# Feed-forward stage: more seven-product weight pairs, result folding through accumulating DMAs, SiLU gating moved into the side work, mixer-only constants moved to the mixer pool

A Trainium2 kernel in Tile, reviewed for correctness before it was run.

## The reference

~~~python
import math
import jax, jax.numpy as jnp
from jax import lax
import numpy as np
D_MODEL = 2048
BATCH = 1
SEQ = 256
DEPTH = 1
MIX_WIDTH = D_MODEL
HG_WIDTH = MIX_WIDTH // 2
DA_WIDTH = MIX_WIDTH - HG_WIDTH
HG_HEADS = 8
HG_DK = HG_WIDTH // HG_HEADS
HG_DV = HG_WIDTH // HG_HEADS
HG_CHUNK = 64
DA_HEADS = 8
DA_DV = DA_WIDTH // DA_HEADS
DA_DH = DA_DV // 2
Q_BLOCK = 128
D_FF = -(-8 * D_MODEL // (3 * 256)) * 256
EPS = 1e-6
LB_FLOOR = 1e-30
LB_CEIL = 1.0 - 1e-6
SPLIT_WIDTHS = [HG_WIDTH] * 5 + [DA_WIDTH] * 3
W_IN_COLS = sum(SPLIT_WIDTHS)
kernel_name = 'hybrid_hgrn2_diffattn_encoder'
def rmsnorm(x, w):
    xf = x.astype(jnp.float32)
    var = jnp.mean(xf * xf, axis=-1, keepdims=True)
    return (xf * lax.rsqrt(var + EPS)).astype(x.dtype) * w
def alibi_slopes(n):
    return jnp.asarray([2.0 ** (-8.0 * (i + 1) / n) for i in range(n)], dtype=jnp.float32)
def log_forget(z, lb):
    lb = jnp.clip(lb, 0.0, LB_CEIL)
    return jnp.logaddexp(jnp.log(jnp.maximum(lb, LB_FLOOR)),
                         jnp.log1p(-lb) + jax.nn.log_sigmoid(z))
def gla_chunk_scan(q, k, v, log_f):
    b, h, s, dk = q.shape
    dv = v.shape[-1]
    nc = s // HG_CHUNK
    def to_chunks(t):
        return jnp.moveaxis(t.reshape(b, h, nc, HG_CHUNK, t.shape[-1]), 2, 0)
    tri = jnp.tril(jnp.ones((HG_CHUNK, HG_CHUNK), dtype=bool))[:, :, None]
    def step(state, inp):
        qc, kc, vc, gc = inp
        a = jnp.cumsum(gc, axis=2)
        o_inter = jnp.einsum('bhtd,bhde->bhte', qc * jnp.exp(a), state)
        diff = a[:, :, :, None, :] - a[:, :, None, :, :]
        decay = jnp.where(tri, jnp.exp(jnp.minimum(diff, 0.0)), 0.0)
        scores = jnp.einsum('bhtd,bhsd,bhtsd->bhts', qc, kc, decay)
        o_intra = jnp.einsum('bhts,bhse->bhte', scores, vc)
        a_last = a[:, :, -1:, :]
        state = (jnp.exp(a_last)[:, :, 0, :, None] * state
                 + jnp.einsum('bhsd,bhse->bhde', kc * jnp.exp(a_last - a), vc))
        return state, o_inter + o_intra
    init = jnp.zeros((b, h, dk, dv), dtype=q.dtype)
    _, o = lax.scan(step, init, (to_chunks(q), to_chunks(k), to_chunks(v), to_chunks(log_f)))
    return jnp.moveaxis(o, 0, 2).reshape(b, h, s, dv)
def hgrn2_mixer(q, zf_fwd, zf_bwd, v, g, lb_fwd, lb_bwd, onorm_w):
    bsz, slen = q.shape[0], q.shape[1]
    def heads(t):
        return jnp.transpose(t.reshape(bsz, slen, HG_HEADS, -1).astype(jnp.float32), (0, 2, 1, 3))
    qh, vh = heads(q), heads(v)
    def one_direction(zf, lb, flip):
        lf = log_forget(heads(zf), lb.reshape(HG_HEADS, 1, HG_DK))
        kh = -jnp.expm1(lf)
        args = (qh, kh, vh, lf)
        if flip:
            args = tuple(jnp.flip(t, axis=2) for t in args)
        o = gla_chunk_scan(*args)
        return jnp.flip(o, axis=2) if flip else o
    o = one_direction(zf_fwd, lb_fwd, False) + one_direction(zf_bwd, lb_bwd, True)
    o = jnp.transpose(o, (0, 2, 1, 3))
    o = rmsnorm(o, onorm_w) * jax.nn.silu(g.reshape(o.shape).astype(jnp.float32))
    return o.reshape(bsz, slen, HG_WIDTH)
def diff_attention(q, k, v, qn_w, kn_w, lam, lam_init, subln_w):
    bsz, slen = q.shape[0], q.shape[1]
    q = rmsnorm(q.reshape(bsz, slen, DA_HEADS, 2, DA_DH), qn_w) * (DA_DH ** -0.5)
    k = rmsnorm(k.reshape(bsz, slen, DA_HEADS, 2, DA_DH), kn_w)
    v = v.reshape(bsz, slen, DA_HEADS, DA_DV)
    slopes = alibi_slopes(DA_HEADS)
    nb = slen // Q_BLOCK
    q_blocks = jnp.moveaxis(q.reshape(bsz, nb, Q_BLOCK, DA_HEADS, 2, DA_DH), 1, 0)
    starts = jnp.arange(nb, dtype=jnp.int32) * Q_BLOCK
    pos_k = jnp.arange(slen, dtype=jnp.int32)
    def block(args):
        q_blk, start = args
        s = jnp.einsum('bthmd,bshmd->bhmts', q_blk, k).astype(jnp.float32)
        pos_q = start + jnp.arange(Q_BLOCK, dtype=jnp.int32)
        dist = jnp.abs(pos_q[:, None] - pos_k[None, :]).astype(jnp.float32)
        s = s - slopes[None, :, None, None, None] * dist
        p = jax.nn.softmax(s, axis=-1)
        attn = p[:, :, 0] - lam * p[:, :, 1]
        return jnp.einsum('bhts,bshe->bthe', attn.astype(v.dtype), v)
    o = lax.map(block, (q_blocks, starts))
    o = jnp.moveaxis(o, 0, 1).reshape(bsz, slen, DA_HEADS, DA_DV)
    o = rmsnorm(o, subln_w) * (1.0 - lam_init)
    return o.reshape(bsz, slen, DA_WIDTH)
def setup_inputs(seed: int = 0) -> dict:
    key = jax.random.key(seed)
    ks = jax.random.split(key, 16)
    f32 = jnp.float32
    def nrm(k, shape, scale):
        return jax.random.normal(k, shape, dtype=f32) * scale
    return {
        'x': nrm(ks[0], (BATCH, SEQ, D_MODEL), 1.0),
        'norm_mix_w': 1.0 + nrm(ks[1], (DEPTH, D_MODEL), 0.02),
        'w_in': nrm(ks[2], (DEPTH, D_MODEL, W_IN_COLS), D_MODEL ** -0.5),
        'hg_lb_logits': 1.0 + nrm(ks[3], (2, DEPTH, HG_WIDTH), 0.1),
        'hg_onorm_w': 1.0 + nrm(ks[4], (DEPTH, HG_DV), 0.02),
        'da_qnorm_w': 1.0 + nrm(ks[5], (DEPTH, DA_DH), 0.02),
        'da_knorm_w': 1.0 + nrm(ks[6], (DEPTH, DA_DH), 0.02),
        'da_lambda': nrm(ks[7], (DEPTH, 4, DA_DH), 0.1),
        'da_subln_w': 1.0 + nrm(ks[8], (DEPTH, DA_DV), 0.02),
        'w_out': nrm(ks[9], (DEPTH, MIX_WIDTH, D_MODEL), MIX_WIDTH ** -0.5),
        'norm_ffn_w': 1.0 + nrm(ks[10], (DEPTH, D_MODEL), 0.02),
        'w_gate': nrm(ks[11], (DEPTH, D_MODEL, D_FF), D_MODEL ** -0.5),
        'w_up': nrm(ks[12], (DEPTH, D_MODEL, D_FF), D_MODEL ** -0.5),
        'w_down': nrm(ks[13], (DEPTH, D_FF, D_MODEL), D_FF ** -0.5),
    }
def reference(x, norm_mix_w, w_in, hg_lb_logits, hg_onorm_w, da_qnorm_w, da_knorm_w,
              da_lambda, da_subln_w, w_out, norm_ffn_w, w_gate, w_up, w_down):
    p_lb = jax.nn.softmax(hg_lb_logits.astype(jnp.float32), axis=1)
    lower_bounds = jnp.cumsum(p_lb, axis=1) - p_lb[:, :1]
    split_idx = list(np.cumsum(SPLIT_WIDTHS)[:-1].tolist())
    for l in range(DEPTH):
        h = rmsnorm(x, norm_mix_w[l])
        proj = jnp.einsum('bsd,dc->bsc', h, w_in[l])
        hq, hf_f, hf_b, hi, hg, dq, dk, dv = jnp.split(proj, split_idx, axis=-1)
        o_hg = hgrn2_mixer(hq, hf_f, hf_b, hi, hg,
                           lower_bounds[0, l], lower_bounds[1, l], hg_onorm_w[l])
        lam_p = da_lambda[l].astype(jnp.float32)
        lam_init = 0.8 - 0.6 * math.exp(-0.3 * l)
        lam = (jnp.exp(jnp.sum(lam_p[0] * lam_p[1])) - jnp.exp(jnp.sum(lam_p[2] * lam_p[3]))
               + lam_init)
        o_da = diff_attention(dq, dk, dv, da_qnorm_w[l], da_knorm_w[l], lam, lam_init,
                              da_subln_w[l])
        mixed = jnp.concatenate([o_hg.astype(x.dtype), o_da.astype(x.dtype)], axis=-1)
        x = x + jnp.einsum('bsc,cd->bsd', mixed, w_out[l])
        h = rmsnorm(x, norm_ffn_w[l])
        u = jax.nn.silu(jnp.einsum('bsd,df->bsf', h, w_gate[l])) * jnp.einsum('bsd,df->bsf', h, w_up[l])
        x = x + jnp.einsum('bsf,fd->bsd', u, w_down[l])
    return x
_drawn_inputs = setup_inputs
def setup_inputs(seed=0):
    import zlib
    import numpy as np
    out = dict(_drawn_inputs(seed))
    spreads = {}
    factors = {'hg_onorm_w': 7.329,
     'da_qnorm_w': 5.378,
     'da_knorm_w': 5.414,
     'da_subln_w': 5.376,
     'norm_ffn_w': 4.564}
    for name, (base, spread) in spreads.items():
        noise = np.random.default_rng([zlib.crc32(name.encode()), seed]).standard_normal(out[name].shape)
        drawn = base * np.exp(spread * noise) if base else spread * noise
        out[name] = __import__('jax').numpy.asarray(drawn.astype(out[name].dtype))
    for name, factor in factors.items():
        out[name] = (out[name] * factor).astype(out[name].dtype)
    return out
~~~

## The kernel before

This version passed the check below.

Parts that the change does not touch are left out, as marked.

~~~python
import math
from collections import deque
from contextlib import ExitStack
import numpy as np
import concourse.bass as bass
import concourse.tile as tile
from concourse import mybir
from concourse.masks import make_identity
from concourse._compat import with_exitstack
F32 = mybir.dt.float32
F32R = mybir.dt.float32r
BF16 = mybir.dt.bfloat16
U8 = mybir.dt.uint8
AF = mybir.ActivationFunctionType
ALU = mybir.AluOpType
AX = mybir.AxisListType
PSUM = bass.MemoryType.PSUM
P = 128
SEQ = 256
TT = SEQ // P
NC = 512
HPC = NC // P
KG = 4
DH = 64
Q = 32
NQ = P // Q
EPS = 1e-6
WARMUP, X_AT = 13, 30
X_CUTS = [2, 2]
KU = 2
RAW_BUFS, HL_BUFS, HAT_BUFS = 5, 3, 5
HL_MORE = 2
PHASES = 2
S_UP = (2, 4)
S_DOWN = ((1, 3, 5, 7), (1, 3, 5))
EVERY_IN, EVERY_OUT, EVERY_FFN, WIDTH = 1, 1, 2, 2
LB_FLOOR = 1e-30
LB_CEIL = 1.0 - 1e-6
LEVELS = [1, 2, 4, 8, 16, 32, 64]
LAM_INIT = 0.8 - 0.6 * math.exp(-0.3 * 0)
def sub_ap(t, off, dims):
    a = t[:] if not isinstance(t, bass.AP) else t
    return bass.AP(a.tensor, a.offset + off, [list(a.ap[0])] + [list(d) for d in dims])
@with_exitstack
def encoder_layer(ctx: ExitStack, tc: tile.TileContext, xT, xr, w_in, w_out, w_gate, w_up, w_down,
                  nmix_w, params,
                  dist, masks, out):
    nc = tc.nc
    NK = xT.shape[1]
    D = NK * P
    NCH_IN = w_in.shape[0]
    G = NCH_IN // 8
    NH = G * HPC
    NCH_D = w_out.shape[0]
    NF = w_gate.shape[0]
    NKF = NF * HPC
    NKG = NK // KG
    DEPTH = (params.shape[1] - NK - 4 - 4 * DH) // (2 * NH)
    const = ctx.enter_context(tc.tile_pool(name="const", bufs=1))
    wpool = ctx.enter_context(tc.tile_pool(name="wpool", bufs=4))
    big = ctx.enter_context(tc.tile_pool(name="big", bufs=1))
    small = ctx.enter_context(tc.tile_pool(name="small", bufs=4))
    mixctx = ctx.enter_context(ExitStack())
    mixp = mixctx.enter_context(tc.tile_pool(name="mixp", bufs=1))
    work = mixctx.enter_context(tc.tile_pool(name="work", bufs=2))
    dram = ctx.enter_context(tc.tile_pool(name="dram", bufs=4, space=bass.MemoryType.DRAM))
    ps_mm = ctx.enter_context(tc.tile_pool(name="ps_mm", bufs=3, space=PSUM))
    ps_tp = ctx.enter_context(tc.tile_pool(name="ps_tp", bufs=2, space=PSUM))
    ps_sc = ctx.enter_context(tc.tile_pool(name="ps_sc", bufs=3, space=PSUM))
    class Stream:
# ... lines 71 to 76 left out
        def load(self, upto):
            while self.nl <= min(upto, len(self.srcs) - 1):
                raw = wpool.tile([P, KU, NC], F32, tag="raw", name="raw", bufs=RAW_BUFS)
# ... lines 80 to 83 left out
        def hl_tiles(self):
# ... lines 85 to 89 left out
            return (pool.tile([P, KU, NC], F32R, tag=t + n, name=t, bufs=HL_MORE if n else HL_BUFS)
                    for t in ("whi", "wlo"))
        def split(self, upto):
            while self.ns <= min(upto, len(self.items) - 1):
                kind, *us = self.items[self.ns]
                self.load(max(us))
                hi, lo = self.hl_tiles()
                with tc.high_priority():
                    tt = nc.vector.tensor_tensor
                    if kind == "unit":
# ... lines 100 to 112 left out
                    for k in cuts:
                        nc.scalar.copy(out=hi[:, k, :], in_=raw[:, k, :])
                        self.last_split = tt(out=lo[:, k, :], in0=raw[:, k, :], in1=hi[:, k, :].bitcast(F32),
                                             op=ALU.subtract)
                self.parts[self.ns] = (hi, lo)
                self.ns += 1
        def next(self):
            i = self.at
            self.at += 1
            ahead = HL_BUFS - 2 + (HL_MORE if self.more is not None else 0)
            j = min(i + ahead, len(self.items) - 1)
            if self.items[i][0] == "unit" and self.more is None:
                self.load(self.items[j][1] + RAW_BUFS)
            self.split(j)
            if self.more is not None:
                nxt = self.items[j + 1:j + 4]
                self.load(min([min(it[1:]) for it in nxt], default=len(self.srcs)) + RAW_BUFS - 1)
            return self.parts.pop(i)
    def halves(src):
        return [src[:, i * KU:(i + 1) * KU, :] for i in range(KG // KU)]
    nmw = const.tile([P, NK], F32, name="nmw")
    nc.scalar.dma_start(out=nmw, in_=nmix_w)
    h_hi = big.tile([P, NK, SEQ], F32R, tag="hhi", name="h_hi")
    h_lo = big.tile([P, NK, SEQ], F32R, tag="hlo", name="h_lo")
    xsb = big.tile([P, TT, D], F32, tag="x", name="xsb")
# ... lines 138 to 146 left out
    for c in range(NCH_D):
        for kg in range(len(KO1) // KG):
            srcs += halves(w_out[c, kg])
    for c in range(NCH_D):
        srcs += halves(w_out[c, len(KO1) // KG])
    items = [("unit", u) for u in range(len(srcs))]
    def pair_plan(pick, n, s):
        steps = []
        def unit(c, i):
            srcs.append(pick(c, i))
            return len(srcs) - 1
        for i in range(max(s) + 1):
            if i in s:
                u, v = unit(0, i), unit(1, i)
                items.extend((("unit", u), ("last", v), ("first sums", u, v), ("second sums", u, v)))
                steps.append(("seven", i))
            else:
                for c in range(2):
                    items.append(("unit", unit(c, i)))
                    steps.append(("plain", i, c))
        for c in range(2):
            for i in range(max(s) + 1, n):
                items.append(("unit", unit(c, i)))
                steps.append(("plain", i, c))
        return steps
    def half(src, i):
        return halves(src[i // 2])[i % 2]
    phases, up_plan, down_plan = [], {}, {}
    for ph in range(PHASES):
        f0, f1 = -(-NF * ph // PHASES), -(-NF * (ph + 1) // PHASES)
        phases.append(range(f0, f1))
        for f in phases[ph]:
            up_plan[f] = pair_plan(lambda c, i: half((w_gate, w_up)[c][f], i), NK // 2, S_UP)
        for cp in range(NCH_D // 2):
            down_plan[ph, cp] = pair_plan(lambda c, i: half(w_down[2 * cp + c], 2 * f0 + i),
                                          2 * (f1 - f0), S_DOWN[ph])
    stream = Stream(srcs, items)
    warm = work.tile([P, NC], BF16, tag="junk", name="warm", bufs=1)
    nc.vector.memset(warm, 0.0)
    wps = ps_tp.tile([P, NC], F32, tag="tp", name="wps")
    for _ in range(WARMUP):
        nc.tensor.matmul(out=wps, lhsT=warm[:, :P], rhs=warm, start=True, stop=True)
    def split_x(xt, k0, n):
        for k in range(n):
            kk = k0 + k
            nc.scalar.activation(out=h_hi[:, kk, :], in_=xt[:, kk % KG, :], func=AF.Copy, scale=nmw[:, kk:kk + 1])
            nc.vector.scalar_tensor_tensor(out=h_lo[:, kk, :], in0=xt[:, kk % KG, :], scalar=nmw[:, kk:kk + 1],
                                           in1=h_hi[:, kk, :].bitcast(F32), op0=ALU.mult, op1=ALU.subtract)
    k0 = 0
    for n in X_CUTS + [KG] * (NKG - 1):
        if k0 % KG == 0:
            xt = work.tile([P, KG, SEQ], F32, tag="zs", name="xt", bufs=2)
        nc.sync.dma_start(out=xt[:, k0 % KG:k0 % KG + n, :], in_=xT[:, k0:k0 + n, :])
        k0 += n
        upto = min(-(-k0 // KU) - 1, RAW_BUFS - 1)
        stream.load(upto)
        split_x(xt, k0 - n, n)
        if upto < HL_BUFS:
            stream.split(upto)
    ident = const.tile([P, P], F32, name="ident")
    make_identity(nc, ident)
    nhalf = const.tile([P, 8], F32, name="nhalf")
    nc.gpsimd.memset(nhalf, -0.5)
    dist_sb = const.tile([P, TT, SEQ], F32, name="dist_sb")
    masks_sb = const.tile([P, len(LEVELS), P], U8, name="masks_sb")
    vec = const.tile([P, params.shape[1]], F32, name="vec")
    nfw = vec[:, 0:NK]
    onw, qnw, kn1, slw = (vec[:, NK + i:NK + i + 1] for i in range(4))
    nlb = 2 * NH * DEPTH
    lbx = vec[:, NK + 4:NK + 4 + nlb].rearrange("p (a h l) -> p a h l", a=2, l=DEPTH)
    lq4 = vec[:, NK + 4 + nlb:].rearrange("p (a b d) -> p a b d", a=2, b=2)
    knw = const.tile([P, 2], F32, name="knw")
    lprod = const.tile([P, 2, DH], F32, name="lprod")
    lsum = const.tile([P, 2], F32, name="lsum")
    lexp = const.tile([P, 2], F32, name="lexp")
    lamv = const.tile([P, TT, 2], F32, name="lamv")
    lbm = const.tile([P, 2, NH], F32, name="lbm")
    lb = const.tile([P, 2, NH], F32, name="lb")
    lbf = const.tile([P, 2, NH], F32, name="lbf")
    oml = const.tile([P, 2, NH], F32, name="oml")
    lbd = const.tile([P, 2, NH], F32, name="lbd")
    ssq1 = const.tile([P, TT, NCH_D], F32, name="ssq1")
    rstd1 = const.tile([P, TT], F32, name="rstd1")
    def rsqrt_mean(ss, n, cols, name):
        v = small.tile([P, cols], F32, tag=f"v{cols}", name=name + "_v")
        nc.vector.tensor_scalar(out=v, in0=ss, scalar1=1.0 / n, scalar2=EPS, op0=ALU.mult, op1=ALU.add)
        r = small.tile([P, cols], F32, tag=f"r{cols}", name=name)
        nc.gpsimd.tensor_tensor(out=r, in0=v, in1=nhalf[:, :cols], op=ALU.pow)
        return r
    def token_rstd(ssq, r):
        tot = small.tile([P, TT], F32, tag="tot", name="tot")
        nc.vector.tensor_reduce(out=tot, in_=ssq, axis=AX.X, op=ALU.add)
        nc.vector.tensor_scalar(out=tot, in0=tot, scalar1=1.0 / D, scalar2=EPS, op0=ALU.mult, op1=ALU.add)
        nc.gpsimd.tensor_tensor(out=r, in0=tot, in1=nhalf[:, :TT], op=ALU.pow)
    def later(out, in_):
        with tc.issue_after(stream.last_load.ins):
            nc.sync.dma_start(out=out, in_=in_)
    def setup():
        for _ in range(X_AT):
            yield
        for c in range(NCH_D):
            cs = slice(c * NC, (c + 1) * NC)
            later(xsb[:, :, cs], xr[:, :, cs])
            for tt in range(TT):
                junk = work.tile([P, NC], F32, tag="junk", name="junk", bufs=1)
                nc.scalar.activation(out=junk, in_=xsb[:, tt, cs], func=AF.Square, accum_out=ssq1[:, tt, c:c + 1])
            yield
            yield
# ... lines 255 to 257 left out
        later(vec, params)
        later(dist_sb, dist)
        yield
        masks_f = work.tile([P, len(LEVELS), P], F32, tag="pk", name="masks_f")
        later(masks_f, masks)
        nc.gpsimd.tensor_copy(out=masks_sb, in_=masks_f)
        yield
        nc.vector.memset(knw, 0.0)
        for m in range(2):
            nc.vector.tensor_copy(out=knw[m * DH:(m + 1) * DH, m:m + 1], in_=kn1[m * DH:(m + 1) * DH, :])
        nc.vector.tensor_scalar(out=qnw, in0=qnw, scalar1=DH ** -0.5, scalar2=None, op0=ALU.mult)
        nc.vector.tensor_scalar(out=slw, in0=slw, scalar1=1.0 - LAM_INIT, scalar2=None, op0=ALU.mult)
        nc.vector.tensor_tensor(out=lprod, in0=lq4[:, :, 0, :], in1=lq4[:, :, 1, :], op=ALU.mult)
        nc.vector.tensor_reduce(out=lsum, in_=lprod, axis=AX.X, op=ALU.add)
        nc.scalar.activation(out=lexp, in_=lsum, func=AF.Exp)
        nc.vector.memset(lamv, 1.0)
        for tt in range(TT):
# ... lines 275 to 280 left out
        nc.vector.tensor_tensor(out=lbx, in0=lbx, in1=over_depth, op=ALU.subtract)
        nc.scalar.activation(out=lbx, in_=lbx, func=AF.Exp)
        nc.vector.tensor_reduce(out=lbm, in_=lbx, axis=AX.X, op=ALU.add)
        nc.vector.reciprocal(out=lbm, in_=lbm)
        nc.vector.tensor_tensor(out=lbx, in0=lbx, in1=over_depth, op=ALU.mult)
        nc.vector.tensor_tensor(out=lb, in0=lbx[:, :, :, 0], in1=lbx[:, :, :, 0], op=ALU.subtract)
        nc.vector.tensor_scalar(out=lb, in0=lb, scalar1=0.0, scalar2=LB_CEIL, op0=ALU.max, op1=ALU.min)
        nc.vector.tensor_scalar(out=lbf, in0=lb, scalar1=LB_FLOOR, scalar2=None, op0=ALU.max)
        nc.vector.tensor_scalar(out=oml, in0=lb, scalar1=-1.0, scalar2=1.0, op0=ALU.mult, op1=ALU.add)
        nc.vector.tensor_tensor(out=lbd, in0=lb, in1=lbf, op=ALU.subtract)
        yield
    kept = {}
    side = deque([setup()])
    turn = [0]
    def pump():
        while side:
            i = turn[0] % min(WIDTH, len(side))
            turn[0] = i + 1
            try:
                next(side[i])
                return
            except StopIteration:
                del side[i]
                turn[0] = i
    def drain():
        while side:
            pump()
    def product(a_hi, a_lo, ks, accs, every):
        nu = len(ks) // KU
        slot = 0
        for i in range(nu):
            whi, wlo = stream.next()
            for tt in range(TT):
                acc = accs[tt]
# ... lines 315 to 326 left out
    def new_accs(other=False):
        pool, tag = (ps_sc, "sc") if other else (ps_mm, "mm")
        return [pool.tile([P, NC], F32, tag=tag, name="acc") for _ in range(TT)]
    m_hi = mixp.tile([P, 2 * NH, SEQ], F32R, name="m_hi")
    m_lo = mixp.tile([P, 2 * NH, SEQ], F32R, name="m_lo")
    def settle(n):
        u = stream.at
        for _ in range(2 * HPC * n):
            yield
            if stream.at >= u + n:
                break
    def regroup(dst, src, tmp, far=3):
        for tt in range(TT):
            with tc.issue_after(stream.last_split.ins):
                nc.vector.transpose(out=tmp[:, :, :, tt, :],
                                    in_=src[:, tt, :].rearrange("p (k b c) -> p b k c", b=NQ, c=Q))
            yield
        via = dram.tile([P, NQ, HPC * TT * Q], F32, tag="via", name="via")
        for q in range(NQ):
            later(via[:, q, :].rearrange("(b c) r -> c b r", c=Q),
                  tmp[q * Q:(q + 1) * Q].rearrange("c b k t i -> c b (k t i)"))
        yield from settle(2)
        later(dst.rearrange("p q k t i -> p (q k t i)"), via.rearrange("p q r -> p (q r)"))
        yield from settle(far)
    def put_mixed(src, head, w):
        tp = ps_tp.tile([P, NC], F32, tag="tp", name="tpo")
        for tt in range(TT):
            nc.tensor.transpose(out=tp[:, tt * P:(tt + 1) * P], in_=src[:, tt, :], identity=ident)
        nc.scalar.activation(out=m_hi[:, head, :], in_=tp[:, :SEQ], func=AF.Copy, scale=w)
        nc.vector.scalar_tensor_tensor(out=m_lo[:, head, :], in0=tp[:, :SEQ], scalar=w,
                                       in1=m_hi[:, head, :].bitcast(F32), op0=ALU.mult, op1=ALU.subtract)
    def head_of(z, hl):
        return z[:, :, hl, :, :].rearrange("p q t i -> p t q i")
    def quarters(a):
        return a.rearrange("p (t q i) -> p t q i", q=NQ, i=Q)
    def gla_head(g, hl):
# ... lines 363 to 367 left out
        pk = work.tile([P, 4, SEQ], F32, tag="pk", name="pk")
        tt6 = work.tile([P, 6, SEQ], F32, tag="six", name="t6")
        t1 = tt6[:, 0:3, :]
        t2 = tt6[:, 3:6, :]
        ks = work.tile([P, SEQ], F32, tag="ks", name="ks")
        st = work.tile([P, TT, SEQ], F32, tag="st", name="st")
        for d, z in enumerate((zf, zb)):
            with tc.issue_after(stream.last_split.ins):
                nc.scalar.activation(out=quarters(t1[:, d, :]), in_=head_of(z, hl), func=AF.Sigmoid)
                nc.scalar.activation(out=quarters(pk[:, 2 + d, :]), in_=head_of(z, hl), func=AF.Sigmoid, scale=-1.0)
        yield
        for d in range(2):
            nc.scalar.activation(out=t1[:, d, :], in_=t1[:, d, :], func=AF.Identity, scale=oml[:, d, head:head + 1],
                                 bias=lbf[:, d, head:head + 1])
            nc.scalar.activation(out=pk[:, 2 + d, :], in_=pk[:, 2 + d, :], func=AF.Identity,
                                 scale=oml[:, d, head:head + 1], bias=lbd[:, d, head:head + 1])
        nc.gpsimd.tensor_copy(out=t1[:, 2, :], in_=t1[:, 0, :])
        yield
        nc.vector.tensor_tensor(out=ks, in0=pk[:, 2, :], in1=pk[:, 3, :], op=ALU.add)
        for d in range(2):
            nc.vector.tensor_tensor(out=quarters(pk[:, d, :]), in0=head_of(zq, hl), in1=quarters(t1[:, 1 + d, :]),
                                    op=ALU.mult)
        yield
        stf = st.rearrange("p j t -> p (j t)")
        sdiag = sub_ap(st, 0, [[SEQ + P, TT], [1, P]])
        tot = {"t": t1, "base": 0, "n": SEQ, "next": 0}
        def operands(m):
            hat = work.tile([P, 2, SEQ], F32, tag="hat", name="hat", bufs=HAT_BUFS)
            nb = SEQ // (2 * m)
            nc.scalar.copy(out=sub_ap(hat, 0, [[SEQ, 2], [2 * m, nb], [m, 2], [1, m]]),
                           in_=sub_ap(pk, 0, [[2 * SEQ, 2], [2 * m, nb], [SEQ + m, 2], [1, m]]))
            tcur, tbase, tn = tot["t"], tot["base"], tot["n"]
            for base, tb in ((2 * SEQ, 0), (0, tn)):
                ap = sub_ap(pk, base, [[2 * m, nb], [SEQ + m, 2], [1, m]])
                tap = sub_ap(tcur, tbase + tb + 1, [[2, nb], [tn - 1, 2], [0, m]])
                nc.vector.tensor_tensor(out=ap, in0=ap, in1=tap, op=ALU.mult)
            if m < LEVELS[-1]:
                nc.vector.tensor_tensor(out=sub_ap(t2, tot["next"], [[tn // 2, 3], [1, tn // 2]]),
# ... lines 406 to 415 left out
        for pair in ((None, 0), (1, 2), (3, 4), (5, 6)):
            hats = [None if li is None else operands(LEVELS[li]) for li in pair]
            yield
            sc = ps_sc.tile([P, 2, TT, P], F32, tag="sc", name="sc")
# ... lines 420 to 431 left out
        sc = ps_sc.tile([P, TT, P], F32, tag="sc", name="sc")
# ... lines 433 to 439 left out
        o = ps_sc.tile([P, TT, P], F32, tag="sc", name="og")
# ... lines 441 to 445 left out
        ss = small.tile([P, TT], F32, tag="ss", name="ss")
        osb = work.tile([P, TT, P], F32, tag="osb", name="osb")
# ... lines 448 to 460 left out
    def att_head(g, hl):
# ... lines 462 to 466 left out
        qk = work.tile([P, 6, SEQ], F32R, tag="six", name="qk")
# ... lines 468 to 479 left out
        st = work.tile([P, TT, SEQ], F32, tag="st", name="at")
        sums = small.tile([P, TT, 2], F32, tag="sums", name="sums")
        pr = work.tile([P, TT, 2, SEQ], F32, tag="pk", name="pr")
        for tt in range(TT):
            sc = ps_sc.tile([P, 2, SEQ], F32, tag="sc", name="sca")
# ... lines 485 to 493 left out
            nmax = small.tile([P, 2], F32, tag="nmax", name="nmax")
# ... lines 495 to 499 left out
        rr = small.tile([P, TT, 2], F32, tag="rr", name="rr")
# ... lines 501 to 503 left out
        for tt in range(TT):
# ... lines 505 to 508 left out
            tpa = ps_tp.tile([P, TT, P], F32, tag="tp", name="tpa")
# ... lines 510 to 516 left out
        o = ps_sc.tile([P, TT, P], F32, tag="sc", name="oa")
# ... lines 518 to 522 left out
        ss = small.tile([P, TT], F32, tag="ss", name="ssa")
        osb = work.tile([P, TT, P], F32, tag="osb", name="osba")
        for tt in range(TT):
            nc.scalar.activation(out=osb[:, tt, :], in_=o[:, tt, :], func=AF.Square, accum_out=ss[:, tt:tt + 1])
        r = rsqrt_mean(ss, P, TT, "ratt")
        yield
        for tt in range(TT):
            nc.scalar.activation(out=osb[:, tt, :], in_=o[:, tt, :], func=AF.Copy, scale=r[:, tt:tt + 1])
        yield
        put_mixed(osb, NH + head, slw[:, 0:1])
        yield
    def evac_in(kind, g, accs):
        if kind in (0, 1, 2, 5, 6):
            t = work.tile([P, TT, NC], F32, tag="zs", name=f"z{kind}", bufs=2)
        elif kind in (3, 7):
            t = work.tile([P, TT, NC], F32, tag="v", name="v")
        else:
            t = work.tile([P, TT, NC], F32, tag="sg", name="sg", bufs=1)
        for tt in range(TT):
            rs = rstd1[:, tt:tt + 1]
            if kind == 4:
                nc.scalar.activation(out=t[:, tt, :], in_=accs[tt], func=AF.Sigmoid, scale=rs)
                nc.vector.scalar_tensor_tensor(out=t[:, tt, :], in0=accs[tt], scalar=rs, in1=t[:, tt, :],
                                               op0=ALU.mult, op1=ALU.mult)
            else:
                nc.scalar.activation(out=t[:, tt, :], in_=accs[tt], func=AF.Copy, scale=rs if "rstd1" in kept else 1.0)
        if kind in (5, 6):
            for tt in range(TT):
                sq = work.tile([P, NC], F32, tag="junk", name="sq", bufs=1)
                nc.scalar.activation(out=sq, in_=t[:, tt, :], func=AF.Square)
                ss = small.tile([P, 8], F32, tag="ss8", name="ss8")
                nc.vector.tensor_reduce(out=ss, in_=sq.rearrange("p (h d) -> p h d", d=DH), axis=AX.X, op=ALU.add)
                r = rsqrt_mean(ss, DH, 8, "rqk")
                tv = t[:, tt, :].rearrange("p (h d) -> p h d", d=DH)
                nc.vector.tensor_tensor(out=tv, in0=tv, in1=r.unsqueeze(2).broadcast_to([P, 8, DH]), op=ALU.mult)
        if kind in (0, 1, 2, 5, 6):
            side.append(turned(kind, g, t, "rstd1" not in kept))
        else:
            kept[(kind, g)] = t
    def turned(kind, g, t, raw):
        if raw:
            while "rstd1" not in kept:
                yield
            for tt in range(TT):
                nc.vector.tensor_scalar(out=t[:, tt, :], in0=t[:, tt, :], scalar1=rstd1[:, tt:tt + 1], scalar2=None,
                                        op0=ALU.mult)
                yield
        zt = work.tile([P, NQ, HPC, TT, Q], F32, tag="zt", name=f"zt{kind}", bufs=3)
        yield from regroup(zt, t, work.tile([P, NQ, HPC, TT, Q], F32, tag="zq", name="zq", bufs=1),
                           5 if kind in (0, 1, 2) and g == 0 else 3)
        kept[(kind, g)] = zt
    for kind, g in order:
# ... lines 575 to 577 left out
        if kind == 0:
            side.extend(gla_head(g, hl) for hl in range(HPC))
        if kind == 6:
            side.extend(att_head(g, hl) for hl in range(HPC))
    while len(side) > HPC:
        pump()
    for c in range(NCH_D):
        accs = new_accs()
        product(m_hi, m_lo, KO1, accs, EVERY_OUT)
        for tt in range(TT):
            xs = xsb[:, tt, c * NC:(c + 1) * NC]
            nc.vector.tensor_tensor(out=xs, in0=accs[tt], in1=xs, op=ALU.add)
    drain()
    h2_hi = big.tile([P, NK, SEQ], F32R, tag="hhi", name="h2_hi")
    h2_lo = big.tile([P, NK, SEQ], F32R, tag="hlo", name="h2_lo")
    ssq2 = const.tile([P, TT, NCH_D], F32, name="ssq2")
    for c in range(NCH_D):
        accs = new_accs()
        product(m_hi, m_lo, KO2, accs, 0)
        for tt in range(TT):
            xs = xsb[:, tt, c * NC:(c + 1) * NC]
            nc.vector.tensor_tensor(out=xs, in0=accs[tt], in1=xs, op=ALU.add)
            junk = work.tile([P, NC], F32, tag="junk", name="junk2", bufs=1)
            nc.scalar.activation(out=junk, in_=xs, func=AF.Square, accum_out=ssq2[:, tt, c:c + 1])
        for k2 in range(HPC // 2):
            tp = ps_tp.tile([P, 2, SEQ], F32, tag="tp", name="tpx")
            for k1 in range(2):
                kk = c * HPC + k2 * 2 + k1
                for tt in range(TT):
                    nc.tensor.transpose(out=tp[:, k1, tt * P:(tt + 1) * P], in_=xsb[:, tt, kk * P:(kk + 1) * P],
                                        identity=ident)
            for k1 in range(2):
                kk = c * HPC + k2 * 2 + k1
                nc.scalar.activation(out=h2_hi[:, kk, :], in_=tp[:, k1, :], func=AF.Copy, scale=nfw[:, kk:kk + 1])
                nc.vector.scalar_tensor_tensor(out=h2_lo[:, kk, :], in0=tp[:, k1, :], scalar=nfw[:, kk:kk + 1],
                                               in1=h2_hi[:, kk, :].bitcast(F32), op0=ALU.mult, op1=ALU.subtract)
    rstd2 = const.tile([P, TT], F32, name="rstd2")
    token_rstd(ssq2, rstd2)
    mixctx.close()
    ffn = ctx.enter_context(tc.tile_pool(name="ffn", bufs=2))
# ... lines 618 to 623 left out
    def split_sums(s, s_hi, s_lo, a_hi, a_lo, kk):
        for hi, lo, x in ((s_hi, s_lo, s[:, 0:3, :]), (a_hi[:, kk, P:2 * P], a_lo[:, kk, P:2 * P], s[:, 3, :])):
            nc.scalar.copy(out=hi, in_=x)
            nc.vector.tensor_tensor(out=lo, in0=x, in1=hi.bitcast(F32), op=ALU.subtract)
    class Acts:
        def __init__(self, a_hi, a_lo, s_hi, s_lo, s):
            self.a, self.s, self.at = (a_hi, a_lo), (s_hi, s_lo), {i: j for j, i in enumerate(s)}
            self.ready = None
        def tile(self, kk, tt):
            return tuple(a[:, kk, tt * P:(tt + 1) * P] for a in self.a)
        def wait(self, i):
            while i not in self.ready:
                pump()
        def sum(self, i, n):
            return self.tile(2 * i, 1) if n == 3 else tuple(s[:, self.at[i], n, :] for s in self.s)
    def pair_product(steps, acts, x, m, every, fold):
        todo = []
        for st in steps:
            if st[0] == "plain":
                _, i, c = st
                todo.append([(x[c][tt], acts.tile(2 * i + k, tt), k) for tt in range(TT) for k in range(KU)])
            else:
                i = st[1]
                todo.append([(m[0], acts.tile(2 * i, 0), 0), (x[0][0], acts.tile(2 * i + 1, 0), 1)])
                todo.append([(x[1][0], acts.sum(i, 3), 1)])
                todo.append([(m[1], acts.sum(i, 0), 0), (m[3], acts.sum(i, 2), 1)])
                todo.append([(m[2], acts.sum(i, 1), 0), (x[0][1], acts.tile(2 * i + 1, 1), 1)])
        left = {}
# ... lines 652 to 656 left out
        for i, group in zip(pair_of, todo):
            acts.wait(i)
            whi, wlo = stream.next()
            for acc, (hi, lo), k in group:
                first = left[id(acc)] == total[id(acc)]
# ... lines 662 to 672 left out
    def new_pair_accs():
        def take(pool, tag, names):
            return [pool.tile([P, NC], F32, tag=tag, name=n) for n in names]
# ... lines 676 to 682 left out
            x10, x11 = take(ps_tp, "tp", ("x10", "x11"))
        pairs[0] += 1
        x, m = [[x00, x01], [x10, x11]], [m1, m5, m6, m7]
        return x, m
    n_up = len(S_UP)
    hs_hi = ffn.tile([P, n_up, 3, P], F32R, name="hs_hi", bufs=1)
    hs_lo = ffn.tile([P, n_up, 3, P], F32R, name="hs_lo", bufs=1)
    def put_sums():
        yield from settle(2)
        stream.more = ffn
        for j, i in enumerate(S_UP):
            r = ffn.tile([P, 2, SEQ], F32, tag="sm", name="r")
            s = ffn.tile([P, 4, P], F32, tag="sm", name="s")
            with tc.issue_after(stream.last_split.ins):
                nc.vector.tensor_tensor(out=r, in0=h2_hi[:, 2 * i:2 * i + 2, :].bitcast(F32),
                                        in1=h2_lo[:, 2 * i:2 * i + 2, :].bitcast(F32), op=ALU.add)
            sums_of(r[:, 0, 0:P], r[:, 0, P:], r[:, 1, 0:P], r[:, 1, P:], [s[:, n, :] for n in range(4)])
            yield
            split_sums(s, hs_hi[:, j], hs_lo[:, j], h2_hi, h2_lo, 2 * i)
            yield
            h_ready.add(i)
    side.append(put_sums())
    h_ready = set(range(NK // 2)) - set(S_UP)
    h_acts = Acts(h2_hi, h2_lo, hs_hi, hs_lo, S_UP)
    h_acts.ready = h_ready
    nkp = max(len(p) for p in phases) * HPC
    n_down = max(len(s) for s in S_DOWN)
    def put_u(f, u, ph, u_hi, u_lo, us_hi, us_lo, ready):
        tmp, ut = (ffn.tile([P, NQ, HPC, TT, Q], F32, tag="ut", name=n) for n in ("uq", "ut"))
        yield from regroup(ut, u, tmp)
        k0 = (f - phases[ph][0]) * HPC
        us = ut.rearrange("p q k t i -> p (k t) q i")
        hi, lo = (a[:, k0:k0 + HPC, :].rearrange("p k (t q i) -> p (k t) q i", q=NQ, i=Q) for a in (u_hi, u_lo))
        with tc.issue_after(stream.last_split.ins):
            nc.scalar.copy(out=hi, in_=us)
        yield
        nc.vector.tensor_tensor(out=lo, in0=us, in1=hi.bitcast(F32), op=ALU.subtract)
        yield
        for j, i in enumerate(S_DOWN[ph]):
            if 2 * i // HPC * HPC == k0:
                k = 2 * i - k0
                s = ffn.tile([P, 4, P], F32, tag="sm", name="s")
                sums_of(ut[:, :, k, 0, :], ut[:, :, k, 1, :], ut[:, :, k + 1, 0, :], ut[:, :, k + 1, 1, :],
                        [s[:, n, :].rearrange("p (q i) -> p q i", i=Q) for n in range(4)])
                yield
                split_sums(s, us_hi[:, j], us_lo[:, j], u_hi, u_lo, 2 * i)
                yield
        ready.update((k0 // 2, k0 // 2 + 1))
    for ph, fs in enumerate(phases):
        u_hi, u_lo = (ffn.tile([P, nkp, SEQ], F32R, tag=t, name=t, bufs=1) for t in ("u_hi", "u_lo"))
        us_hi, us_lo = (ffn.tile([P, n_down, 3, P], F32R, tag=t, name=t, bufs=1) for t in ("us_hi", "us_lo"))
        ready = set()
        for f in fs:
            x, m = new_pair_accs()
            u = ffn.tile([P, TT, NC], F32, tag="u", name="u")
            v = ffn.tile([P, TT, NC], F32, tag="v2", name="v", bufs=1)
            def fold():
                tt = nc.vector.tensor_tensor
                nc.scalar.copy(out=u[:, 0, :], in_=m[0])
                tt(out=u[:, 1, :], in0=u[:, 0, :], in1=m[2], op=ALU.add)
                tt(out=v[:, 0, :], in0=u[:, 1, :], in1=m[1], op=ALU.add)
                tt(out=u[:, 1, :], in0=u[:, 1, :], in1=m[3], op=ALU.add)
                tt(out=v[:, 1, :], in0=u[:, 1, :], in1=m[1], op=ALU.add)
            pair_product(up_plan[f], h_acts, x, m, EVERY_FFN, fold)
            for tt in range(TT):
                nc.vector.tensor_tensor(out=u[:, tt, :], in0=u[:, tt, :], in1=x[0][tt], op=ALU.add)
                nc.scalar.activation(out=u[:, tt, :], in_=u[:, tt, :], func=AF.Silu, scale=rstd2[:, tt:tt + 1])
            for tt in range(TT):
                nc.vector.tensor_tensor(out=v[:, tt, :], in0=v[:, tt, :], in1=x[1][tt], op=ALU.add)
                nc.vector.scalar_tensor_tensor(out=u[:, tt, :], in0=v[:, tt, :], scalar=rstd2[:, tt:tt + 1],
                                               in1=u[:, tt, :], op0=ALU.mult, op1=ALU.mult)
            side.append(put_u(f, u, ph, u_hi, u_lo, us_hi, us_lo, ready))
        u_acts = Acts(u_hi, u_lo, us_hi, us_lo, S_DOWN[ph])
        u_acts.ready = ready
        for cp in range(NCH_D // 2):
            x, m = new_pair_accs()
            xs = [[xsb[:, tt, (2 * cp + c) * NC:(2 * cp + c + 1) * NC] for tt in range(TT)] for c in range(2)]
            def fold():
                t = ffn.tile([P, NC], F32, tag="v2", name="t", bufs=1)
                def add(to, what):
                    nc.vector.tensor_tensor(out=to, in0=to, in1=what, op=ALU.add)
                nc.scalar.copy(out=t, in_=m[0])
                add(xs[0][0], t)
                add(t, m[2])
                add(xs[1][0], t)
                add(xs[1][0], m[1])
                add(t, m[3])
                add(xs[0][1], t)
                add(xs[1][1], t)
                add(xs[1][1], m[1])
            pair_product(down_plan[ph, cp], u_acts, x, m, EVERY_FFN, fold)
            for c in range(2):
                for tt in range(TT):
                    nc.vector.tensor_tensor(out=xs[c][tt], in0=x[c][tt], in1=xs[c][tt], op=ALU.add)
                    if ph == PHASES - 1:
                        nc.sync.dma_start(out=out[tt * P:(tt + 1) * P, (2 * cp + c) * NC:(2 * cp + c + 1) * NC],
                                          in_=xs[c][tt])
def _pieces(w):
    k, n = w.shape
    return w.reshape(k // (KG * P), KG, P, n // NC, NC).transpose(3, 0, 2, 1, 4)
def _layout(i):
    d = i["x"].shape[-1]
    nk = d // P
    x = i["x"].reshape(SEQ, d)
    nh = i["hg_lb_logits"].shape[-1] // P
    dep = i["hg_lb_logits"].shape[1]
    t = np.arange(SEQ)
    dist = np.abs(t[:, None] - t[None, :]).astype(np.float32)
    s = np.arange(P)
    masks = np.zeros((P, len(LEVELS), P), np.float32)
    for li, m in enumerate(LEVELS):
        masks[:, li, :] = (s[:, None] // (2 * m) == s[None, :] // (2 * m)) & (s[:, None] // m != s[None, :] // m)
    col = lambda a, r: np.tile(a.reshape(-1), r).reshape(P, 1)
    return {
        "xT": x.T.reshape(nk, P, SEQ).transpose(1, 0, 2),
        "xr": x.reshape(TT, P, d).transpose(1, 0, 2),
        "w_in": _pieces(i["w_in"][0]),
# ... lines 800 to 812 left out
def kernel(**inputs):
    import concourse.bacc as _bacc
    from concourse.bass_utils import run_bass_kernel_spmd as _run
    arrays = {k: np.asarray(v) for k, v in inputs.items()}
    d = arrays["x"].shape[-1]
    arrays = {f"in_{k}": np.ascontiguousarray(v) for k, v in _layout(arrays).items()}
    nc = _bacc.Bacc("TRN2", target_bir_lowering=False, num_devices=1)
    args = [nc.dram_tensor(k, a.shape, mybir.dt.from_np(a.dtype), kind="ExternalInput").ap()
            for k, a in arrays.items()]
    args.append(nc.dram_tensor("out", (SEQ, d), F32, kind="ExternalOutput").ap())
    with tile.TileContext(nc, schedule_with_timeline_sim=True) as tc:
        encoder_layer(tc, *args)
    r = _run(nc, [arrays], core_ids=[0])
    return np.asarray(r.results[0]["out"]).reshape(1, SEQ, d)
~~~

## The change

The feed-forward products use the seven-multiplication scheme on more weight pairs (three per up block, five and four per down phase), which saves TensorE time. Part of the work of combining partial products leaves VectorE: SWDGE DMAs with `accum_op=ALU.add` add into `u`, `v` and the residual. SiLU and gating move into the `put_u` generator, so they run under the next block's matmuls. Constants that only the mixer uses go into `mixp`, which makes room for the larger sum tiles in `ffn`.

~~~diff
--- before.py
+++ after.py
@@ -30,10 +30,10 @@
 KU = 2
 RAW_BUFS, HL_BUFS, HAT_BUFS = 5, 3, 5
 HL_MORE = 2
 PHASES = 2
-S_UP = (2, 4)
-S_DOWN = ((1, 3, 5, 7), (1, 3, 5))
+S_UP = (1, 3, 5)
+S_DOWN = ((1, 3, 5, 7, 9), (1, 3, 5, 7))
 EVERY_IN, EVERY_OUT, EVERY_FFN, WIDTH = 1, 1, 2, 2
 LB_FLOOR = 1e-30
 LB_CEIL = 1.0 - 1e-6
 LEVELS = [1, 2, 4, 8, 16, 32, 64]
@@ -202,14 +202,14 @@
         stream.load(upto)
         split_x(xt, k0 - n, n)
         if upto < HL_BUFS:
             stream.split(upto)
-    ident = const.tile([P, P], F32, name="ident")
+    ident = mixp.tile([P, P], F32, name="ident")
     make_identity(nc, ident)
     nhalf = const.tile([P, 8], F32, name="nhalf")
     nc.gpsimd.memset(nhalf, -0.5)
-    dist_sb = const.tile([P, TT, SEQ], F32, name="dist_sb")
-    masks_sb = const.tile([P, len(LEVELS), P], U8, name="masks_sb")
+    dist_sb = mixp.tile([P, TT, SEQ], F32, name="dist_sb")
+    masks_sb = mixp.tile([P, len(LEVELS), P], U8, name="masks_sb")
     vec = const.tile([P, params.shape[1]], F32, name="vec")
     nfw = vec[:, 0:NK]
     onw, qnw, kn1, slw = (vec[:, NK + i:NK + i + 1] for i in range(4))
     nlb = 2 * NH * DEPTH
@@ -706,9 +706,17 @@
     h_acts = Acts(h2_hi, h2_lo, hs_hi, hs_lo, S_UP)
     h_acts.ready = h_ready
     nkp = max(len(p) for p in phases) * HPC
     n_down = max(len(s) for s in S_DOWN)
-    def put_u(f, u, ph, u_hi, u_lo, us_hi, us_lo, ready):
+    def put_u(f, u, v, ph, u_hi, u_lo, us_hi, us_lo, ready):
+        yield from settle(2)
+        for tt in range(TT):
+            rs = rstd2[:, tt:tt + 1]
+            with tc.issue_after(stream.last_split.ins):
+                nc.scalar.activation(out=u[:, tt, :], in_=u[:, tt, :], func=AF.Silu, scale=rs)
+            nc.vector.scalar_tensor_tensor(out=u[:, tt, :], in0=v[:, tt, :], scalar=rs, in1=u[:, tt, :],
+                                           op0=ALU.mult, op1=ALU.mult)
+            yield
         tmp, ut = (ffn.tile([P, NQ, HPC, TT, Q], F32, tag="ut", name=n) for n in ("uq", "ut"))
         yield from regroup(ut, u, tmp)
         k0 = (f - phases[ph][0]) * HPC
         us = ut.rearrange("p q k t i -> p (k t) q i")
@@ -737,40 +745,40 @@
             u = ffn.tile([P, TT, NC], F32, tag="u", name="u")
             v = ffn.tile([P, TT, NC], F32, tag="v2", name="v", bufs=1)
             def fold():
                 tt = nc.vector.tensor_tensor
+                t = ffn.tile([P, NC], F32, tag="sm", name="t")
                 nc.scalar.copy(out=u[:, 0, :], in_=m[0])
-                tt(out=u[:, 1, :], in0=u[:, 0, :], in1=m[2], op=ALU.add)
-                tt(out=v[:, 0, :], in0=u[:, 1, :], in1=m[1], op=ALU.add)
-                tt(out=u[:, 1, :], in0=u[:, 1, :], in1=m[3], op=ALU.add)
-                tt(out=v[:, 1, :], in0=u[:, 1, :], in1=m[1], op=ALU.add)
+                for c in range(2):
+                    nc.scalar.copy(out=v[:, c, :], in_=m[1])
+                tt(out=t, in0=u[:, 0, :], in1=m[2], op=ALU.add)
+                tt(out=u[:, 1, :], in0=t, in1=m[3], op=ALU.add)
+                nc.gpsimd.dma_start(out=v[:, 0, :], in_=t, accum_op=ALU.add)
+                nc.gpsimd.dma_start(out=v[:, 1, :], in_=u[:, 1, :], accum_op=ALU.add)
             pair_product(up_plan[f], h_acts, x, m, EVERY_FFN, fold)
+            xg = ffn.tile([P, TT, NC], F32, tag="ut", name="xg")
             for tt in range(TT):
-                nc.vector.tensor_tensor(out=u[:, tt, :], in0=u[:, tt, :], in1=x[0][tt], op=ALU.add)
-                nc.scalar.activation(out=u[:, tt, :], in_=u[:, tt, :], func=AF.Silu, scale=rstd2[:, tt:tt + 1])
+                nc.scalar.copy(out=xg[:, tt, :], in_=x[0][tt])
+            nc.gpsimd.dma_start(out=u, in_=xg, accum_op=ALU.add)
             for tt in range(TT):
                 nc.vector.tensor_tensor(out=v[:, tt, :], in0=v[:, tt, :], in1=x[1][tt], op=ALU.add)
-                nc.vector.scalar_tensor_tensor(out=u[:, tt, :], in0=v[:, tt, :], scalar=rstd2[:, tt:tt + 1],
-                                               in1=u[:, tt, :], op0=ALU.mult, op1=ALU.mult)
-            side.append(put_u(f, u, ph, u_hi, u_lo, us_hi, us_lo, ready))
+            side.append(put_u(f, u, v, ph, u_hi, u_lo, us_hi, us_lo, ready))
         u_acts = Acts(u_hi, u_lo, us_hi, us_lo, S_DOWN[ph])
         u_acts.ready = ready
         for cp in range(NCH_D // 2):
             x, m = new_pair_accs()
             xs = [[xsb[:, tt, (2 * cp + c) * NC:(2 * cp + c + 1) * NC] for tt in range(TT)] for c in range(2)]
             def fold():
-                t = ffn.tile([P, NC], F32, tag="v2", name="t", bufs=1)
-                def add(to, what):
-                    nc.vector.tensor_tensor(out=to, in0=to, in1=what, op=ALU.add)
-                nc.scalar.copy(out=t, in_=m[0])
-                add(xs[0][0], t)
-                add(t, m[2])
-                add(xs[1][0], t)
-                add(xs[1][0], m[1])
-                add(t, m[3])
-                add(xs[0][1], t)
-                add(xs[1][1], t)
-                add(xs[1][1], m[1])
+                t = ffn.tile([P, 2, NC], F32, tag="v2", name="t12", bufs=1)
+                t3 = ffn.tile([P, NC], F32, tag="sm", name="t3")
+                tt = nc.vector.tensor_tensor
+                nc.scalar.copy(out=t[:, 0, :], in_=m[0])
+                tt(out=t[:, 1, :], in0=t[:, 0, :], in1=m[2], op=ALU.add)
+                tt(out=t3, in0=t[:, 1, :], in1=m[3], op=ALU.add)
+                for c in range(2):
+                    tt(out=xs[1][c], in0=xs[1][c], in1=m[1], op=ALU.add)
+                for to, what in ((xs[0][0], t[:, 0, :]), (xs[1][0], t[:, 1, :]), (xs[0][1], t3), (xs[1][1], t3)):
+                    nc.gpsimd.dma_start(out=to, in_=what, accum_op=ALU.add)
             pair_product(down_plan[ph, cp], u_acts, x, m, EVERY_FFN, fold)
             for c in range(2):
                 for tt in range(TT):
                     nc.vector.tensor_tensor(out=xs[c][tt], in0=x[c][tt], in1=xs[c][tt], op=ALU.add)
~~~

## The check

The check is the build for the chip, then a run in the instruction-level simulator with its race detector on. The run must end, and the outputs must be finite and agree with the reference within bounds. The ways it can end:

A. it passes
B. a data race: two accesses to the same memory (SBUF, PSUM or DRAM) that nothing orders, a PSUM bank conflict among them
C. a semaphore race: a wait that different increments can meet, or an increment or clear that is not ordered with a wait and can change what the wait sees
D. deadlock or hang: instructions wait on each other for ever, whether the build finds the cycle, the simulator stops, or the run times out
E. NaN or inf turns up in an output or on the way
F. wrong values: finite, but they differ from the reference by more than the check allows
G. a read of memory that was never written or still holds another tile's data, or an access out of bounds
H. the build refuses the kernel: no space, an operand or instruction that the hardware rules do not allow, or a check of the builder such as low-precision accumulation
I. the chip stops the program with an error

## The review, before the run

**SBUF space.** Per partition, `hs_hi`/`hs_lo` grow by 3072 B and `us_hi`/`us_lo` by 3072 B. Moving `ident` (512), `dist_sb` (2048) and `masks_sb` (896) gives back 3456 B.
- `ffn` holds 16384 (extra weight halves) + 9216 + 4096 (`sm`) + 8192 (`ut`) + 49152 (`u_hi`, `u_lo`) + 15360 + 8192 (`u`) + 4096 (`v2`) = 114688 B.
- Add `wpool` 45056, `big` 49152, `const` about 2368 and `small` about 1280, for about 212544 B.
- The Trainium skill's SBUF page leaves about 208 KiB (212992 B) after the descriptor scratch. It fits, by a few hundred bytes.
- `xg`, `t`, `t12` and `t3` do not enlarge their tags.

**Lifetime of the moved constants.** `ident` is last read by the `tpx` transposes. `dist_sb` and `masks_sb` are used only in generators emptied by `drain()`. All of this precedes `mixctx.close()`, and the feed-forward regroup uses `nc.vector.transpose`, which needs no identity. Safe.

**Algebra, up.** Old: u0=m0, u1=m0+m2+m3, v0=m0+m2+m1, v1=u1+m1. New: both `v` halves start as m1, `t`=m0+m2 and u1=`t`+m3. The DMAs then add `t` to v0 and u1 to v1. These are equal.

**Algebra, down.** `xs[1][c]` gets m1 for both token halves. xs00 gets m0, xs10 gets m0+m2, and xs01 and xs11 get m0+m2+m3. These are equal to the old sums.

**Ordering of the accumulating DMAs.** Every destination is fully written first: `v` by two scalar copies, `u` by a copy and an add, `xsb` earlier. Tile sees write-after-write on those. The DMA reading `u[:, 1, :]` and the later `dma_start(out=u, in_=xg, ...)` form a write-after-read pair that it also tracks. The VectorE adds on `v` and `xs` follow as reads of DMA results. The DMA page of the Trainium skill allows accumulation only from GpSimd, which is where these are issued. All are float32, with at most 1024 elements per partition.

**Slots of `v2` (one buffer).** `v` now lives until the second gating op in `put_u`. The next write is the following block's `fold`, about 18 weight items later, while `put_u` waits for only two items first. If the gating is traced late, it still depends only on `u`, `v` and `rstd2`, never on the next `fold`. No cycle.

**Slots of `ut` (two buffers).** This deserves the least trust: `xg` now competes with `uq` and `ut`, and `xg` frees the x[0] banks.
- A cycle would need `xg` to wait on a `uq` whose `via` DMAs are traced several items later, behind loads that need the blocked matmuls, while the other slot is also stuck.
- `uq` is filled and its `via` DMAs traced early in the next block. A live `ut` is released by copies and sums that wait on no future load. `xg` itself is freed by one DMA.
- Up to two lagging `put_u` generators still leave one slot able to free.

**Slots of `sm` (two buffers).** `put_sums` has finished all three pairs before the first `fold`, because `acts.wait(5)` precedes it. Later users are all short-lived.

**First seven-step now at pair 1.** `acts.wait(1)` pumps `put_sums` before item 2. `settle(2)` is bounded at 16 yields, so it ends. Item 1 calls `load` up to unit 7, which finds a raw slot free at the latest when unit 2 releases its own. Unit 2's readers end at item 5, and none of them depends on that load. After the switch, `load` is bounded by units still needed.

**Indices.** Phases are 6 and 5 blocks, so 12 and 10 pairs; maxima 9 and 7 are in range. Pair 9 maps to `k0`=16, the fifth block. Plain steps remain after the last seven-step in every plan.

**Numerics.** A few more seven-product pairs on hi/lo-split float32r should cost little accuracy. No uninitialised read was found.

Chances: A 77%, B 4%, C 2%, D 7%, E 1%, F 3%, G 1%, H 4%, I 1%.
Forecast: A.

## The result

The version passed the check. It also gave the right result on a Trainium2 chip.

## Which parts matter

Each of these was run through the same check:

- the change without its part at lines 34 to 35 (from `S_UP = (2, 4)`) of the kernel before: passed the check
- the change without its part at lines 761 to 772 (from `t = ffn.tile([P, NC], F32, tag="v2", name="t", bufs=1)`) of the kernel before: passed the check

## Why

**Accumulating DMAs in the up blocks.** In `fold`, `nc.scalar.copy(out=v[:, c, :], in_=m[1])` writes both halves of `v`. Only then does `nc.gpsimd.dma_start(out=v[:, 0, :], in_=t, accum_op=ALU.add)` add into one half, and its twin into the other.

The DMA page of the Trainium skill says that an accumulate reads its destination and writes it back later, and that nothing holds the bytes in between. Here the two DMAs have disjoint destinations. Every other access to `v` is ordered by tracked dependences: the copies come before, and the `x[1][tt]` adds and the gating in `put_u` come after. Without the two copies, the DMA would have read bytes that this `v` had never written, which is case G (not run).

**`u` as source and as destination.** `u[:, 1, :]` feeds the DMA into `v[:, 1, :]`. Later `nc.gpsimd.dma_start(out=u, in_=xg, accum_op=ALU.add)` adds into it. Both are traced with plain access patterns, so the second waits for the first. If the order were lost, `v` could gain the x[0] product and the values would be wrong (not run).

**Sums.** Up: v0 = m1 + (m0+m2), and v1 = m1 + (m0+m2+m3), as before. Down: `xs[1][c]` receives m1 once per token half. The four DMAs then add m0, m0+m2 and twice m0+m2+m3 to four different slices. The separate `t` and `t3` keep each source intact. In the down `fold`, dropping m1 or adding it twice would have been case F (not run).

**Space.** The sum tiles grow by 6144 B per partition, and 3456 B come back from `ident`, `dist_sb` and `masks_sb`. The review's count ends near 212544 B against about 208 KiB. By that count, leaving the three tiles in `const` would have overrun (not run). Moving them is safe because their last readers come before `mixctx.close()`.

**`v2` with one buffer.** Three seven-steps of four items and three plain pairs of two items make 18 items up to the last seven-step of an up block. `put_u` starts its gating after `settle(2)`, so `v` should have its last reader traced well before the next `fold`; the exact distance depends on the pump spacing, which is in left-out lines. That reader reads only `u`, `v` and `rstd2`.

**`ut` with two buffers.** `xg` now shares the tag with `uq` and `ut`, and it frees the x[0] banks. The `via` DMAs that release `uq` are queued behind `stream.last_load`. If the pumps trace them early in the next block, the loads before them belong to items that the x[0] banks of the following block do not gate; the pump spacing is in left-out lines. The build found no deadlock.

**Pair 1 as first seven-step.** `acts.wait(1)` pumps `put_sums` until `h_ready` holds 1. `split_sums` overwrites part of `h2_hi` and `h2_lo` only for pairs in `S_UP`, which every up block takes as "seven".

**What the runs settle.** The full change passed. It also passed with the old `S_UP`/`S_DOWN`, and again with the old down `fold`. So neither of these parts is needed for the others to be correct. No run leaves out the pool moves, the up `fold` or the move of the gating.

The pump spacing, the place where `fold` is called and the helper `sums_of` are in left-out lines. The error margin against the bounds is not shown.

## On a chip

A simulator pass by itself leaves open how accumulating DMAs and real engine timing behave on silicon. Here the result printed above says that the version also gave the right values on a Trainium2 chip. How many runs that was is not shown.

## The review in hindsight

The forecast was right. Two steps decided it. The sums of both `fold` versions were written out term by term and found equal. Each accumulating DMA's destination was traced back to a full earlier write.

The space count also held. It left only a few hundred bytes, and it depends on left-out lines allocating nothing large in `ffn`; the build showed that the kernel fits.

The weakest step was the `ut` argument: "Up to two lagging `put_u` generators still leave one slot able to free." That was stated, not counted. Listing the first writes of the tag in order (`xg`, `uq`, `ut`, then the next block's `xg`), with the releasing reader of each, would have closed it more firmly. The pump spacing needed for an exact count is in lines left out, so naming this place as least trusted was reasonable.

## What to carry to other kernels

When adds move from an engine to accumulating DMAs, check that the destination is fully written first, that no other access to the same bytes, accumulate or plain, is in flight beside an accumulate, that the source is not overwritten before the DMA completes, and that later readers and writers wait for completion. Write out each final sum term by term against the old code. When a tile joins an existing tag, list the first writes in code order and name what releases each slot. When sum tiles grow, recount bytes per partition, and check the last reader of anything moved into a pool that closes.
